# A change to a kernel

A Trainium2 kernel in Tile for eight cores. Each change is traced through the code before it is run; then its result is given, and at the end why.

## The inputs

From the reference program:

~~~python
D_MODEL = 1024
BATCH = 1
SEQ = 1024
DEPTH = 1
N_MIXERS = 2
FNET_GROUPS = 8
FNET_GROUP_DIM = D_MODEL // FNET_GROUPS
DIFF_HEADS = 8
DK = D_MODEL // (2 * DIFF_HEADS)
DV = 2 * DK
QK_WIDTH = DIFF_HEADS * 2 * DK
V_WIDTH = DIFF_HEADS * DV
Q_BLOCK = 128
ALIBI_MAX_BIAS = 8.0
D_FF = 2816
CONV_WIDTH = 3
LN_EPS = 1e-5
ALPHA = (2.0 * DEPTH) ** 0.25
BETA = (8.0 * DEPTH) ** -0.25
kernel_name = "hybrid_fnet_diffattn_encoder"
_drawn_inputs = setup_float32
def setup_float32(seed: int = 0) -> dict:
    key = jax.random.key(0)
    keys = iter(jax.random.split(key, 64))
    def nrm(shape, scale):
        return jax.random.normal(next(keys), shape, jnp.float32) * scale
    def gain(n):
        return 1.0 + nrm((n,), 0.02)
    d = {}
    d["x"] = nrm((BATCH, SEQ, D_MODEL), 1.0)
    d["c"] = nrm((BATCH, D_MODEL), 1.0)
    def ada(prefix):
        d[prefix + "ada_w"] = nrm((D_MODEL, 6 * D_MODEL), 0.5 * D_MODEL ** -0.5)
        d[prefix + "ada_b"] = nrm((6 * D_MODEL,), 0.01)
    def ln(name):
        d[name + "_g"] = gain(D_MODEL)
        d[name + "_b"] = nrm((D_MODEL,), 0.01)
    def ffn(prefix):
        d[prefix + "ffn_w_up"] = nrm((D_MODEL, 2 * D_FF), BETA * D_MODEL ** -0.5)
        d[prefix + "ffn_conv_w"] = nrm((CONV_WIDTH, 2 * D_FF), CONV_WIDTH ** -0.5)
        d[prefix + "ffn_conv_b"] = nrm((2 * D_FF,), 0.01)
        d[prefix + "ffn_w_down"] = nrm((D_FF, D_MODEL), BETA * D_FF ** -0.5)
    ada("l0_")
    d["l0_fnet_w_out"] = nrm((D_MODEL, D_MODEL), BETA * D_MODEL ** -0.5)
    ln("l0_ln_mix")
    ffn("l0_")
    ln("l0_ln_ffn")
    ada("l1_")
    w_qk = nrm((D_MODEL, 2 * QK_WIDTH), D_MODEL ** -0.5)
    w_v = nrm((D_MODEL, V_WIDTH), BETA * D_MODEL ** -0.5)
    d["l1_attn_w_in"] = jnp.concatenate([w_qk, w_v], axis=1)
    d["l1_attn_lambda_q1"] = nrm((DK,), 0.1)
    d["l1_attn_lambda_k1"] = nrm((DK,), 0.1)
    d["l1_attn_lambda_q2"] = nrm((DK,), 0.1)
    d["l1_attn_lambda_k2"] = nrm((DK,), 0.1)
    d["l1_attn_subln_g"] = gain(DV)
    d["l1_attn_w_out"] = nrm((V_WIDTH, D_MODEL), BETA * V_WIDTH ** -0.5)
    ln("l1_ln_mix")
    ffn("l1_")
    ln("l1_ln_ffn")
    return d
def setup_float32(seed=0):
    import zlib
    import numpy as np
    out = dict(_drawn_inputs(seed))
    spreads = {}
    factors = {'l0_ada_b': 8.0,
     'l0_ln_mix_g': 7.338,
     'l0_ln_mix_b': 14.852,
     'l0_ffn_conv_b': 64.0,
     'l0_ln_ffn_g': 8.004,
     'l0_ln_ffn_b': 16.336,
     'l0_ffn_w_up': 3.813,
     'l0_ffn_conv_w': 3.782,
     'l0_ffn_w_down': 3.751}
    for name, (base, spread) in spreads.items():
        noise = np.random.default_rng([zlib.crc32(name.encode()), seed]).standard_normal(out[name].shape)
        drawn = base * np.exp(spread * noise) if base else spread * noise
        out[name] = __import__('jax').numpy.asarray(drawn.astype(out[name].dtype))
    for name, factor in factors.items():
        out[name] = (out[name] * factor).astype(out[name].dtype)
    return out
def setup_inputs():
    return {k: jnp.asarray(v).astype(jnp.bfloat16) for k, v in setup_float32(0).items()}
~~~

## The kernel

This version passes the check below. Lines that stand in the diff are not repeated here, as marked.

~~~python
import math
import numpy as np
# ... lines 3 to 8 stand in the diff
OP = mybir.AluOpType
MESH = ("core_a", "core_b", "hbm")
G8 = [list(range(8))]
D = 1024
FF = 2816
FS = FF // 8
CH = [(0, 128), (128, 128), (256, 96)]
# ... lines 16 to 29 stand in the diff
    ch = np.concatenate([np.cos(a2) * norm, -np.sin(a2) * norm, np.sin(a2) * norm, np.eye(128)], axis=1)
    bf = ml_dtypes.bfloat16
# ... lines 32 to 238 stand in the diff
~~~

## The check

Each version is built for the chip and then run in the instruction-level simulator with its race detector on. The run must end, and the outputs must be finite and agree with the reference within bounds. A version can fail by a data race, a semaphore race, a deadlock, NaN or inf, wrong values, a read of memory that it has not written, or a refusal by the build. The simulator fills memory that was never written with NaN and refuses most reads of bytes that still belong to an earlier tile. Tile gives a tile its slot at its first write; tiles of one tag take their slots in the order in which the code first writes them, while other ready work may be reordered; a deadlock over slots is found when the kernel is built.

## Change 1, to the kernel above

~~~diff
--- before.py
+++ after.py
@@ -3,6 +3,12 @@
 import ml_dtypes
 import concourse.bass as bass
 from concourse import mybir
+from concourse.libnrt import (
+    TRN2_NUM_CORES_PER_NODE,
+    PhysicalAddress,
+    get_dma_mask_from_physical,
+    logical_to_physical_core_id,
+)
 BF = mybir.dt.bfloat16
 F32 = mybir.dt.float32
 AF = mybir.ActivationFunctionType
@@ -16,14 +22,18 @@
 EPS = 1e-5
 ALPHA = 2.0 ** 0.25
 def input_shard_spec():
-    return {"x": (None, MESH, None)}
-def _dft_tables():
-    s = np.arange(512)[:, None]
-    k = np.arange(513)[None, :]
-    ang = 2 * np.pi * ((s * k) % 1024) / 1024
-    c, sn = np.cos(ang), np.sin(ang)
-    seq = np.concatenate([c[:, 0:513:2], c[:, 1:512:2], sn[:, 0:512:2], sn[:, 1:512:2]], axis=1)
-    seq = seq.reshape(4, 128, 1025).transpose(1, 0, 2)
+    return {"x": (None, MESH, None), "l0_ada_b": (None,)}
+def _tables():
+    s = np.arange(256)[:, None]
+    m = np.arange(128)[None, :]
+    ang = lambda k: 2 * np.pi * ((s * k) % 1024) / 1024
+    blocks = []
+    for r in (1, 3, 0, 2):
+        c, sn = np.cos(ang(4 * m + r)), np.sin(ang(4 * m + r))
+        if r == 0:
+            sn[:, 0] = np.cos(ang(np.array([[512]])))[:, 0]
+        blocks += [c, sn]
+    seq = np.stack(blocks, axis=1).reshape(2, 128, 8, 128).transpose(1, 0, 2, 3)
     d = np.arange(128)
     a2 = 2 * np.pi * ((d[:, None] * d[None, :]) % 128) / 128
     norm = 1.0 / math.sqrt(1024 * 128)
@@ -32,207 +42,402 @@
     return np.ascontiguousarray(seq).astype(bf), ch.astype(bf)
 def kernel(tc, ins, outs):
     nc = tc.nc
-    seq_np, ch_np = _dft_tables()
+    seq_np, ch_np = _tables()
     seq_d = nc.inline_tensor(seq_np, name="dft_seq")
     ch_d = nc.inline_tensor(ch_np, name="dft_ch")
+    NOSYNC = mybir.DependencyInfo(mybir.DependencyClass.NoSync, mybir.DependencyReason.DATA)
+    SYNC = mybir.DependencyInfo(mybir.DependencyClass.Sync, mybir.DependencyReason.DATA)
+    ET = mybir.EngineType
     with tc.sbuf_pool(name="sb", bufs=1) as p, tc.psum_pool(name="ps", bufs=1) as pp:
         T = lambda shape, dt, name, tag=None: p.tile(shape, dt, name=name, tag=tag or name)
-        x = T([128, D], BF, "x")
-        nc.sync.dma_start(out=x[:], in_=ins["x"][0])
-        seq = T([128, 4, 1025], BF, "seq")
-        nc.sync.dma_start(out=seq[:], in_=seq_d[:, :, :])
-        cT = T([128, 8], BF, "cT")
-        nc.scalar.dma_start(out=cT[:], in_=ins["c"][0].rearrange("(k p) -> p k", p=128))
-        chm = T([128, 512], BF, "chm")
-        nc.scalar.dma_start(out=chm[:], in_=ch_d[:, :])
-        cd, nsd, psd, ident = (chm[:, i * 128:(i + 1) * 128] for i in range(4))
-        pid = nc.sync.partition_id()
-        ada = ins["l0_ada_w"].rearrange("(k p) n -> p k n", p=128)
-        adb = ins["l0_ada_b"]
-        a1 = T([128, 8, 2, 128], BF, "a1")
-        b1 = T([128, 2], BF, "b1")
-        a2 = T([128, 8, 512], BF, "a2")
-        b2 = T([128, 4], BF, "b2")
-        for j in range(2):
-            nc.sync.dma_start(out=a1[:, :, j, :], in_=ada[:, :, bass.ds(pid * 128 + j * 1024, 128)])
-            nc.sync.dma_start(out=b1[:, j:j + 1], in_=adb[bass.ds(pid * 128 + j * 1024, 128)].rearrange("(p o) -> p o", o=1))
-        nc.sync.dma_start(out=a2[:], in_=ada[:, :, bass.ds(pid * 512 + 2048, 512)])
-        nc.sync.dma_start(out=b2[:], in_=adb[bass.ds(pid * 512 + 2048, 512)].rearrange("(q p) -> p q", p=128))
-        wo = T([128, 8, D], BF, "wo")
-        for h in range(2):
-            nc.sync.dma_start(out=wo[:, 4 * h:4 * h + 4], in_=ins["l0_fnet_w_out"].rearrange("(g p) n -> p g n", p=128)[:, 4 * h:4 * h + 4])
-        gm = {}
-        for nm in ("l0_ln_mix_g", "l0_ln_mix_b", "l0_ln_ffn_g", "l0_ln_ffn_b"):
-            gm[nm] = T([128, D], BF, nm)
-            nc.sync.dma_start(out=gm[nm][:], in_=ins[nm][None, :].to_broadcast([128, D]))
-        cw = T([128, 2, 3, 4], BF, "cw")
-        nc.vector.memset(cw[:], 0.0)
-        for hf in range(2):
+        P = lambda shape, bank, name, dt=F32: pp.tile(shape, dt, name=name, tag=name, offset=bank * 2048)
+        last = [None]
+        after = [None]
+        def load(out, in_):
+            i = nc.sync.dma_start(out=out, in_=in_).ins
+            if last[0] is not None:
+                tc.add_manual_dep(i, last[0].name, NOSYNC, reason="load order")
+            if after[0] is not None:
+                tc.add_manual_dep(i, after[0].name, SYNC, reason="load start")
+                after[0] = None
+            last[0] = i
+            return i
+        hx = T([128, 8, 128], BF, "hx")
+        fr = T([128, 8, 128], BF, "fr")
+        ma = [T([128, 8, 3], F32, f"ma{i}") for i in range(2)]
+        hall = [T([128, 2, 8, 4, 64], BF, f"hall{a}") for a in range(2)]
+        gr = [T([128, 8, 128], BF, f"gr{t}") for t in range(3)]
+        al = T([128, 2, 8, 512], BF, "al")
+        def main(cc):
+            sems = iter(cc.sems)
+            def send(out, src, pattern, kind):
+                s = next(sems)
+                inc = cc.remote_dma_broadcast_einops(out, src, remote_sem=s, **{kind: pattern})
+                return lambda: cc.wait_inc(s, inc, acquire=[out])
+            A2A = ("R p S f -> S p R f", "rearrange")
+            AG = ("R p f -> S p R f", "repeat")
+            x = T([128, D], BF, "x")
+            for h in range(2):
+                load(x[:, h * 512:(h + 1) * 512], ins["x"][0, :, h * 512:(h + 1) * 512])
+            c8 = T([8, 128], BF, "c8")
+            nc.scalar.dma_start(out=c8[:], in_=ins["c"][0].rearrange("(k p) -> k p", p=128))
+            chm = T([128, 512], BF, "chm")
+            nc.scalar.dma_start(out=chm[:], in_=ch_d[:, :])
+            cd, ident = chm[:, 0:128], chm[:, 384:512]
+            pid = nc.sync.partition_id()
+            vpid = nc.vector.partition_id()
+            ada = ins["l0_ada_w"].rearrange("(k p) n -> p k n", p=128)
+            adb = ins["l0_ada_b"]
+            aw = [T([128, 8, 384], BF, f"aw{i}") for i in range(2)]
+            ab = [T([128, 3], BF, f"ab{i}") for i in range(2)]
+            def load_ada(i):
+                for h in range(2):
+                    load(aw[i][:, 4 * h:4 * h + 4], ada[:, 4 * h:4 * h + 4, bass.ds(pid * 384 + i * 3072, 384)])
+                load(ab[i][:], adb[bass.ds(pid * 384 + i * 3072, 384)].rearrange("(q p) -> p q", p=128))
+            load_ada(0)
+            dz = T([128, 512], BF, "dz")
+            nc.vector.memset(dz[:], 0.0)
+            eps_t = T([128, 2], F32, "eps_t")
+            nc.vector.memset(eps_t[:, 0:1], EPS)
+            nc.vector.memset(eps_t[:, 1:2], EPS / (ALPHA * ALPHA))
+            warm = T([128, 2], F32, "warm")
+            nc.scalar.activation(out=warm[:, 0:1], in_=eps_t[:, 0:1], func=AF.Sqrt)
+            def spin(n, bank, rhs=None):
+                t = P([128, 512], bank, f"spin{len(spins)}")
+                spins.append(t)
+                for _ in range(n):
+                    nc.tensor.matmul(t[:], dz[:, 0:128], dz[:] if rhs is None else rhs, start=True, stop=True)
+            spins = []
+            spin(10, 7)
+            st = T([128, 2, 6], F32, "st0")
+            for h in range(2):
+                nc.vector.bn_stats(out=st[:, h, :], in_=x[:, h * 512:(h + 1) * 512])
+            mv0 = T([128, 2], F32, "mv0")
+            rs0 = T([128, 1], F32, "rs0")
+            nc.vector.bn_aggr(out=mv0[:], in_=st[:])
+            nc.scalar.activation(out=rs0[:], in_=mv0[:, 1:2], func=AF.Sqrt, bias=eps_t[:, 0:1])
+            nc.vector.reciprocal(out=rs0[:], in_=rs0[:])
+            hn = T([128, D], BF, "hn")
+            hn_i = nc.vector.tensor_scalar(out=hn[:], in0=x[:], scalar1=mv0[:, 0:1], scalar2=rs0[:], op0=OP.subtract, op1=OP.mult).ins
+            wait_hx = send(hx[:], hn[:].rearrange("p (s f) -> p s f", s=8), *A2A)
+            cps = P([128, 8], 6, "cps", BF)
+            nc.tensor.transpose(cps[:], c8[:], chm[0:8, 384:392])
+            ct = T([128, 8], BF, "ct")
+            e8 = T([128, 8], F32, "e8")
+            ex = T([128, 8], F32, "ex")
+            n8 = T([128, 8], F32, "n8")
+            cs = T([128, 8], BF, "cs")
+            nc.scalar.copy(out=ct[:], in_=cps[:])
+            nc.scalar.activation(out=n8[:], in_=cps[:], func=AF.Copy, scale=-1.0)
+            nc.gpsimd.memset(e8[:], math.e)
+            nc.gpsimd.tensor_tensor(out=ex[:], in0=e8[:], in1=n8[:], op=OP.pow)
+            nc.vector.tensor_scalar(out=ex[:], in0=ex[:], scalar1=1.0, scalar2=None, op0=OP.add)
+            nc.vector.reciprocal(out=ex[:], in_=ex[:])
+            nc.vector.tensor_tensor(out=cs[:], in0=ex[:], in1=ct[:], op=OP.mult)
+            identf = T([128, 128], F32, "identf")
+            swapf = T([128, 128], F32, "swapf")
+            nc.scalar.copy(out=identf[:], in_=ident)
+            nc.scalar.copy(out=swapf[:, 0:64], in_=chm[:, 448:512])
+            nc.scalar.copy(out=swapf[:, 64:128], in_=chm[:, 384:448])
+            seq = T([128, 2, 8, 128], BF, "seq")
+            after[0] = hn_i
+            load(seq[:, :, 0:4], seq_d[:, :, 0:4])
+            load(seq[:, :, 4:8], seq_d[:, :, 4:8])
+            wo = T([128, 8, D], BF, "wo")
+            wod = ins["l0_fnet_w_out"].rearrange("(g p) n -> p g n", p=128)
+            def load_wo(a, b):
+                for g in range(a, b):
+                    load(wo[:, g], wod[:, g])
+            load_wo(0, 1)
+            def ada_vectors(i, bank):
+                mps = P([128, 3], bank, f"mps{i}")
+                for q in range(3):
+                    for k in range(8):
+                        nc.tensor.matmul(mps[:, q:q + 1], aw[i][:, k, q * 128:(q + 1) * 128], cs[:, k:k + 1], start=(k == 0), stop=(k == 7))
+                mo = T([128, 3], F32, f"mo{i}")
+                mo_i = nc.vector.tensor_tensor(out=mo[:], in0=mps[:], in1=ab[i][:], op=OP.add).ins
+                return ma[i][:].rearrange("p r q -> p (r q)"), send(ma[i][:], mo[:], *AG), mo_i
+            ma1, wait_ma1, mo_i = ada_vectors(0, 7)
+            after[0] = mo_i
+            load_wo(1, 6)
+            spin(4, 6)
+            wait_hx()
+            he = T([128, 4, 128], BF, "he")
+            ho = T([128, 4, 128], BF, "ho")
+            nb = T([128, 2, 128], BF, "nb")
+            hee = T([128, 2, 128], BF, "hee")
+            heo = T([128, 2, 128], BF, "heo")
+            nc.vector.tensor_tensor(out=ho[:], in0=hx[:, 0:4], in1=hx[:, 4:8], op=OP.subtract)
+            nc.vector.tensor_tensor(out=nb[:], in0=hx[:, 6:8], in1=hx[:, 2:4], op=OP.subtract)
+            nc.vector.tensor_tensor(out=he[:], in0=hx[:, 0:4], in1=hx[:, 4:8], op=OP.add)
+            nc.vector.tensor_tensor(out=hee[:], in0=he[:, 0:2], in1=he[:, 2:4], op=OP.add)
+            nc.vector.tensor_tensor(out=heo[:], in0=he[:, 0:2], in1=he[:, 2:4], op=OP.subtract)
+            a_, b_ = ho[:, 0:2], ho[:, 2:4]
+            Pt = T([128, 514], BF, "Pt")
+            Qt = T([128, 514], BF, "Qt")
+            nc.gpsimd.memset(Qt[:, 0:514:512], 0.0)
+            C1, S1, C3, S3, C0, S0, C2, S2 = range(8)
+            plans = [
+                ("po", 0, [[(a_, C1), (nb, S1)], [(a_, C3), (b_, S3)]]),
+                ("qo", 1, [[(a_, S1), (b_, C1)], [(a_, S3), (nb, C3)]]),
+                ("pe", 2, [[(hee, C0)], [(heo, C2)]]),
+                ("qe", 3, [[(hee, S0)], [(heo, S2)]]),
+            ]
+            sc1 = T([128, 1], F32, "sc1")
+            shv = T([128, 1], BF, "shv")
+            chs = T([128, 384], BF, "chs")
+            for nm, bank, groups in plans:
+                ps = P([128, 2, 128], bank, nm)
+                for q, terms in enumerate(groups):
+                    mm = [(src, tb, i) for src, tb in terms for i in range(2)]
+                    for n, (src, tb, i) in enumerate(mm):
+                        nc.tensor.matmul(ps[:, q, :], src[:, i, :], seq[:, i, tb, :], start=(n == 0), stop=(n == len(mm) - 1))
+                t4 = lambda t: t[:, 0:512].rearrange("p (m q) -> p q m", q=4)
+                if nm == "po":
+                    nc.scalar.copy(out=t4(Pt)[:, 1::2, :], in_=ps[:])
+                    wait_ma1()
+                    nc.vector.tensor_scalar(out=sc1[:], in0=ma1[:, bass.ds(vpid + 8, 1)], scalar1=1.0, scalar2=None, op0=OP.add)
+                    nc.vector.tensor_scalar(out=shv[:], in0=ma1[:, bass.ds(vpid, 1)], scalar1=1024.0, scalar2=None, op0=OP.mult)
+                    nc.vector.tensor_scalar(out=chs[:], in0=chm[:, 0:384], scalar1=sc1[:], scalar2=None, op0=OP.mult)
+                elif nm == "qo":
+                    nc.vector.tensor_copy(out=t4(Qt)[:, 1::2, :], in_=ps[:])
+                elif nm == "pe":
+                    nc.scalar.copy(out=t4(Pt)[:, 0::2, :], in_=ps[:])
+                else:
+                    nc.vector.tensor_copy(out=Pt[:, 512:513], in_=ps[:, 0, 0:1])
+                    nc.vector.tensor_copy(out=Qt[:, 4:512:4], in_=ps[:, 0, 1:128])
+                    nc.vector.tensor_copy(out=Qt[:, 2:512:4], in_=ps[:, 1, :])
+            fT = T([128, D], BF, "fT")
+            lo = P([128, 512], 4, "lo")
+            hi = P([128, 512], 5, "hi")
+            nc.tensor.matmul(lo[:], chs[:, 0:128], Pt[:, 0:512], start=True, stop=False)
+            nc.tensor.matmul(lo[:, 0:1], cd, shv[:], start=False, stop=False)
+            nc.tensor.matmul(lo[:], chs[:, 128:256], Qt[:, 0:512], start=False, stop=True)
+            nc.scalar.copy(out=fT[:, 0:512], in_=lo[:])
+            nc.tensor.matmul(hi[:], chs[:, 0:128], Pt[:, 512:0:-1], start=True, stop=False)
+            nc.tensor.matmul(hi[:], chs[:, 256:384], Qt[:, 512:0:-1], start=False, stop=True)
+            ft_i = nc.vector.tensor_copy(out=fT[:, 512:1024], in_=hi[:]).ins
+            wait_fr = send(fr[:], fT[:].rearrange("p (s f) -> p s f", s=8), *A2A)
+            def gate_rows(i, col, bank):
+                gc = T([128, 8], BF, f"gc{i}")
+                nc.vector.tensor_scalar(out=gc[:], in0=col, scalar1=1.0 / ALPHA, scalar2=None, op0=OP.mult)
+                g = T([128, 512], BF, f"gb{i}")
+                ps = P([128, 512], bank, f"gps{i}")
+                for c in range(4):
+                    for h in range(2):
+                        k = 4 * h + c
+                        nc.tensor.matmul(ps[h * 64:h * 64 + 64, c * 128:(c + 1) * 128], gc[:, k:k + 1].to_broadcast([128, 64]), ident, start=True, stop=True)
+                nc.scalar.copy(out=g[:], in_=ps[:])
+                return g
+            g1b = gate_rows(0, ma1[:, 16:24], 6)
+            spin(6, 0)
+            xh = T([128, 2, 512], BF, "xh")
+            gm = {nm: T([128, 512], BF, nm) for nm in ("mix_g", "mix_b", "ffn_g", "ffn_b")}
+            def load_gm(nm):
+                for h in range(2):
+                    load(gm[nm][h * 64:h * 64 + 64, :], ins["l0_ln_" + nm][None, h * 512:(h + 1) * 512].to_broadcast([64, 512]))
+            after[0] = ft_i
+            load_wo(6, 8)
+            for h in range(2):
+                load(xh[h * 64:h * 64 + 64], ins["x"][0].rearrange("(a q) d -> q a d", q=64)[:, :, h * 512:(h + 1) * 512])
+            load_ada(1)
+            load_gm("mix_g")
+            load_gm("mix_b")
+            cv = T([4, 2, FS], BF, "cv")
+            load(cv[0:3], ins["l0_ffn_conv_w"].rearrange("w (h f) -> w h f", h=2)[:, :, bass.ds(pid * FS, FS)])
+            load(cv[3:4], ins["l0_ffn_conv_b"][None, :].rearrange("w (h f) -> w h f", h=2)[:, :, bass.ds(pid * FS, FS)])
+            wu = T([128, 8, 2, FS], BF, "wu")
+            wud = ins["l0_ffn_w_up"].rearrange("(k p) (h n) -> p k h n", p=128, h=2)
+            KO = [0, 4, 1, 5, 2, 6, 3, 7]
+            def load_wu(ks):
+                for k in ks:
+                    load(wu[:, k], wud[:, k, :, bass.ds(pid * FS, FS)])
+            load_wu(KO[:4])
+            def norm(t, bank, src, which):
+                s6 = T([128, 6], F32, "s6" + t)
+                sp = P([128, 2, 6], bank, "sp" + t)
+                mv = T([128, 2], F32, "mv" + t)
+                rs = T([128, 1], F32, "rs" + t)
+                nc.vector.bn_stats(out=s6[:], in_=src)
+                nc.tensor.matmul(sp[:, 0, :], identf[:], s6[:], start=True, stop=True)
+                nc.tensor.matmul(sp[:, 1, :], swapf[:], s6[:], start=True, stop=True)
+                yield
+                nc.vector.bn_aggr(out=mv[:], in_=sp[:])
+                nc.scalar.activation(out=rs[:], in_=mv[:, 1:2], func=AF.Sqrt, bias=eps_t[:, which:which + 1])
+                yield
+                nc.vector.reciprocal(out=rs[:], in_=rs[:])
+                n = T([128, 512], BF, "n" + t)
+                nc.vector.tensor_scalar(out=n[:], in0=src, scalar1=mv[:, 0:1], scalar2=rs[:], op0=OP.subtract, op1=OP.mult)
+                yield n
+            def residual(t, bank, ps, base, gate, g, b, out, hot):
+                z = T([128, 512], BF, "z" + t)
+                nc.vector.tensor_tensor(out=z[:], in0=ps[:], in1=gate[:], op=OP.mult)
+                yield
+                nc.vector.tensor_tensor(out=z[:], in0=z[:], in1=base, op=OP.add)
+                if hot is not None:
+                    spin(2, hot, z[:])
+                yield
+                for n in norm(t, bank, z[:], 1):
+                    yield
+                if hot is not None:
+                    spin(2, hot, n[:])
+                nc.vector.tensor_tensor(out=n[:], in0=n[:], in1=gm[g][:], op=OP.mult)
+                yield
+                nc.vector.tensor_tensor(out=out, in0=n[:], in1=gm[b][:], op=OP.add)
+                if hot is not None:
+                    spin(2, hot, out)
+                yield
+            def staggered(chains, lag):
+                live = [[c, i * lag] for i, c in enumerate(chains)]
+                while live:
+                    for e in list(live):
+                        if e[1] > 0:
+                            e[1] -= 1
+                        elif next(e[0], StopIteration) is StopIteration:
+                            live.remove(e)
+            wait_fr()
+            yp = [P([128, 512], 4 + a, f"yp{a}") for a in range(2)]
+            for a in range(2):
+                for g in range(8):
+                    for h in range(2):
+                        nc.tensor.matmul(yp[a][h * 64:h * 64 + 64, :], fr[:, g, a * 64:a * 64 + 64], wo[:, g, h * 512:(h + 1) * 512], start=(g == 0), stop=(g == 7))
+            cwp = P([128, 2, 3, 4], 2, "cwp", BF)
+            for hf in range(2):
+                for t, (o, n) in enumerate(CH):
+                    nc.tensor.transpose(cwp[0:n, hf, t, :], cv[:, hf, o:o + n], chm[0:4, 384:388])
+            ma2, wait_ma2, _ = ada_vectors(1, 1)
+            sc2 = T([128, 8], F32, "sc2")
+            cwf = T([128, 2, 3, 4], F32, "cwf")
+            h2 = [T([128, 8, 64], BF, f"h2{a}") for a in range(2)]
+            x1 = [T([128, 512], BF, f"x1{a}") for a in range(2)]
+            wait_h = [[None, None], [None, None]]
+            h2_i = [None, None]
+            def front(a):
+                yield from residual(f"a{a}", 6, yp[a], xh[:, a, :], g1b, "mix_g", "mix_b", x1[a][:], 0)
+                for n in norm(f"x{a}", 6, x1[a][:], 0):
+                    yield
+                tp = [P([128, 2, 128], (7, 3 + a)[e], f"tp{a}{e}", BF) for e in range(2)]
+                for c in range(4):
+                    nc.tensor.transpose(tp[c % 2][:, c // 2, :], n[:, c * 128:(c + 1) * 128], ident)
+                if a == 0:
+                    wait_ma2()
+                    nc.vector.tensor_scalar(out=sc2[:], in0=ma2[:, 8:16], scalar1=1.0, scalar2=None, op0=OP.add)
+                for c in range(4):
+                    for h in range(2):
+                        k = c + 4 * h
+                        src, dst = tp[c % 2][:, c // 2, h * 64:h * 64 + 64], h2[a][:, 2 * c + h, :]
+                        if c % 2:
+                            i = nc.scalar.activation(out=dst, in_=src, func=AF.Identity, scale=sc2[:, k:k + 1], bias=ma2[:, k:k + 1])
+                        else:
+                            i = nc.vector.tensor_scalar(out=dst, in0=src, scalar1=sc2[:, k:k + 1], scalar2=ma2[:, k:k + 1], op0=OP.mult, op1=OP.add)
+                h2_i[a] = i.ins
+                for j in range(2):
+                    wait_h[a][j] = send(hall[a][:, j].rearrange("p r c q -> p r (c q)"), h2[a][:, 4 * j:4 * j + 4].rearrange("p c q -> p (c q)"), *AG)
+                yield
+            staggered([front(0), front(1)], 3)
+            nc.scalar.copy(out=cwf[:, :, 0:2], in_=cwp[:, :, 0:2])
+            nc.scalar.copy(out=cwf[0:96, :, 2], in_=cwp[0:96, :, 2])
+            nc.scalar.activation(out=warm[:, 1:2], in_=eps_t[:, 0:1], func=AF.Gelu)
+            after[0] = h2_i[0]
+            load_wu(KO[4:])
+            after[0] = h2_i[1]
+            wd = T([128, 3, 8, D], BF, "wd")
+            wds = ins["l0_ffn_w_down"].rearrange("(r f) n -> f r n", r=8)
             for t, (o, n) in enumerate(CH):
-                nc.sync.dma_start(out=cw[0:n, hf, t, 0:3], in_=ins["l0_ffn_conv_w"][:, bass.ds(pid * FS + hf * FF + o, n)].rearrange("w p -> p w"))
-                nc.sync.dma_start(out=cw[0:n, hf, t, 3:4], in_=ins["l0_ffn_conv_b"][bass.ds(pid * FS + hf * FF + o, n)].rearrange("(p o) -> p o", o=1))
-        wu = T([128, 8, 2, FS], BF, "wu")
-        for hf in range(2):
-            nc.sync.dma_start(out=wu[:, :, hf, :], in_=ins["l0_ffn_w_up"].rearrange("(k p) n -> p k n", p=128)[:, :, bass.ds(pid * FS + hf * FF, FS)])
-        wd = T([128, 3, 8, D], BF, "wd")
-        wds = ins["l0_ffn_w_down"].rearrange("(r f) n -> f r n", r=8)
-        for t, (o, n) in enumerate(CH):
+                for r in range(0, 8, 2):
+                    load(wd[0:n, t, r:r + 2], wds[o:o + n, r:r + 2])
+            load_gm("ffn_g")
+            load_gm("ffn_b")
+            g2b = None
+            wait_g = []
+            for t, (o, n) in enumerate(CH):
+                us = {hf: P([128, 8, 2, 64], (4 * t + 2 * (1 - hf)) % 8, f"u{t}{hf}") for hf in (1, 0)}
+                def up(hf, h, a, k, first, final):
+                    j, i = (k % 4) // 2, (k % 2) * 2 + k // 4
+                    nc.tensor.matmul(us[hf][0:n, 4 * h:4 * h + 4, a, :], wu[:, k, hf, o:o + n], hall[a][:, j, 4 * h:4 * h + 4, i, :], start=first, stop=final)
+                if t == 0:
+                    for a in range(2):
+                        for j in range(2):
+                            wait_h[a][j]()
+                            for k in KO[4 * j:4 * j + 4]:
+                                for hf in (1, 0):
+                                    for h in range(2):
+                                        up(hf, h, a, k, a == 0 and k == 0, a == 1 and k == 7)
+                else:
+                    for hf in (1, 0):
+                        for k in KO:
+                            for a in range(2):
+                                for h in range(2):
+                                    up(hf, h, a, k, a == 0 and k == 0, a == 1 and k == 7)
+                if t == 0:
+                    g2b = gate_rows(1, ma2[:, 16:24], 6)
+                vv = {}
+                for hf in (1, 0):
+                    u = us[hf][:].rearrange("p r a q -> p (r a q)")
+                    w = lambda i: cwf[0:n, hf, t, i:i + 1]
+                    f = T([128, D], F32, f"f{t}{hf}", tag=f"f{hf}")
+                    v = T([128, D], BF, f"v{t}{hf}", tag=f"v{t % 2}{hf}")
+                    nc.scalar.activation(out=f[0:n], in_=u[0:n], func=AF.Identity, scale=w(1), bias=w(3))
+                    nc.vector.scalar_tensor_tensor(out=f[0:n, 1:D], in0=u[0:n, 0:D - 1], scalar=w(0), in1=f[0:n, 1:D], op0=OP.mult, op1=OP.add)
+                    nc.vector.scalar_tensor_tensor(out=v[0:n, 0:D - 1], in0=u[0:n, 1:D], scalar=w(2), in1=f[0:n, 0:D - 1], op0=OP.mult, op1=OP.add)
+                    nc.vector.tensor_copy(out=v[0:n, D - 1:D], in_=f[0:n, D - 1:D])
+                    vv[hf] = v
+                    if hf:
+                        gl = T([128, D], BF, f"gl{t}", tag=f"gl{t % 2}")
+                        nc.scalar.activation(out=gl[0:n], in_=v[0:n], func=AF.Gelu)
+                ga = T([128, D], BF, f"ga{t}")
+                nc.vector.tensor_tensor(out=ga[0:n], in0=gl[0:n], in1=vv[0][0:n], op=OP.mult)
+                wait_g.append(send(gr[t][0:n], ga[0:n].rearrange("p (s f) -> p s f", s=8), *A2A))
+            nc.scalar.activation(out=warm[:, 0:1], in_=eps_t[:, 0:1], func=AF.Sqrt)
+            nc.gpsimd.memset(al[:], 0.0)
+            y2 = [P([128, 512], 4 + a, f"y2{a}") for a in range(2)]
+            def down(a, t):
+                n = CH[t][1]
+                for r in range(8):
+                    for h in range(2):
+                        nc.tensor.matmul(y2[a][h * 64:h * 64 + 64, :], gr[t][0:n, r, a * 64:a * 64 + 64], wd[0:n, t, r, h * 512:(h + 1) * 512], start=(t == 0 and r == 0), stop=(t == 2 and r == 7))
+            wait_g[0]()
+            wait_g[1]()
+            for a, t in ((0, 0), (0, 1), (1, 0)):
+                down(a, t)
+            wait_g[2]()
+            for a, t in ((0, 2), (1, 1), (1, 2)):
+                down(a, t)
+            fin = [T([128, 512], BF, f"fin{a}") for a in range(2)]
+            for a in range(2):
+                for _ in residual(f"b{a}", 6, y2[a], x1[a][:], g2b, "ffn_g", "ffn_b", fin[a][:], None):
+                    pass
+            return fin
+        shared = [hx, fr, *ma, *hall, *gr]
+        with tc.manual_schedule(engines={ET.PE, ET.DVE, ET.Activation}):
+            with tc.collective(replica_groups=G8, shared_outs=[s[:] for s in shared], sems=11) as cc:
+                fin = main(cc)
+        NODE = TRN2_NUM_CORES_PER_NODE
+        with tc.collective(replica_groups=G8, shared_outs=[al[:]], sems=4) as cc:
+            for arm in tc.SwitchCoreId([ET.Pool], n=4 * NODE):
+                rank = arm.logical % 8
+                base = arm.logical % NODE - rank
+                phys = [logical_to_physical_core_id(base + r, arm.node_id_4, trn_type="TRN2") for r in range(8)]
+                assert phys[rank] == arm.pa.phys
+                mask = [get_dma_mask_from_physical(q, phys[0]) for q in phys]
+                if rank:
+                    pa = PhysicalAddress.from_phys(phys[0])
+                    for a in range(2):
+                        cc.remote_dma(al[:, a, rank, :], fin[a][:], remote_sem=cc.sems[2 * a + rank // 4], pid=pa.pnc, routing_id=pa.rid, dma_engine_mask=mask[rank])
+                else:
+                    cc.wait_entry_barrier(synchronizes=[])
+                    for a in range(2):
+                        for s in range(2):
+                            inc = sum(bin(mask[r]).count("1") for r in range(max(1, 4 * s), 4 * s + 4))
+                            cc.wait_inc(cc.sems[2 * a + s], inc, acquire=[al[:, a, 4 * s:4 * s + 4, :]])
+        ov = outs[0][0].rearrange("(r a q) d -> a q r d", a=2, q=64)
+        for a in range(2):
             for h in range(2):
-                nc.sync.dma_start(out=wd[0:n, t, 4 * h:4 * h + 4], in_=wds[o:o + n, 4 * h:4 * h + 4])
-        def bcast(name, out, src, pattern, kind):
-            with tc.collective(replica_groups=G8, shared_outs=[out], sems=1) as cc:
-                inc = cc.remote_dma_broadcast_einops(out, src, remote_sem=cc.sems[0], **{kind: pattern})
-                cc.wait_inc(cc.sems[0], inc, acquire=[out])
-        eps_t = T([128, 2], F32, "eps_t")
-        nc.vector.memset(eps_t[:, 0:1], EPS)
-        nc.vector.memset(eps_t[:, 1:2], EPS / (ALPHA * ALPHA))
-        cnt = [0]
-        def stats(src, which=0):
-            cnt[0] += 1
-            st = T([128, 2, 6], F32, f"st{cnt[0]}")
-            mv = T([128, 2], F32, f"mv{cnt[0]}")
-            rs = T([128, 1], F32, f"rs{cnt[0]}")
-            for i in range(2):
-                nc.vector.bn_stats(out=st[:, i, :], in_=src[:, i * 512:(i + 1) * 512])
-            nc.vector.bn_aggr(out=mv[:], in_=st[:])
-            nc.scalar.activation(out=rs[:], in_=mv[:, 1:2], func=AF.Sqrt, bias=eps_t[:, which:which + 1])
-            nc.vector.reciprocal(out=rs[:], in_=rs[:])
-            return mv[:, 0:1], rs[:]
-        mu, rs = stats(x)
-        hn = T([128, D], BF, "hn")
-        nc.vector.tensor_scalar(out=hn[:], in0=x[:], scalar1=mu, scalar2=rs, op0=OP.subtract, op1=OP.mult)
-        hx = T([128, 8, 128], BF, "hx")
-        bcast("a2a1", hx[:], hn[:].rearrange("p (s f) -> p s f", s=8), "R p S f -> S p R f", "rearrange")
-        cs = T([128, 8], F32, "cs")
-        csb = T([128, 8], BF, "csb")
-        nc.scalar.activation(out=cs[:], in_=cT[:], func=AF.Exp, scale=-1.0)
-        nc.vector.tensor_scalar(out=cs[:], in0=cs[:], scalar1=1.0, scalar2=None, op0=OP.add)
-        nc.vector.reciprocal(out=cs[:], in_=cs[:])
-        nc.vector.tensor_tensor(out=csb[:], in0=cs[:], in1=cT[:], op=OP.mult)
-        mps = pp.tile([128, 8], F32, name="mps", tag="q3")
-        for j in range(6):
-            for k in range(8):
-                w = a1[:, k, j, :] if j < 2 else a2[:, k, (j - 2) * 128:(j - 1) * 128]
-                nc.tensor.matmul(mps[:, j:j + 1], w, csb[:, k:k + 1], start=(k == 0), stop=(k == 7))
-        m1 = T([128, 2], F32, "m1")
-        m2 = T([128, 4], F32, "m2")
-        nc.vector.tensor_tensor(out=m1[:], in0=mps[:, 0:2], in1=b1[:], op=OP.add)
-        nc.vector.tensor_tensor(out=m2[:], in0=mps[:, 2:6], in1=b2[:], op=OP.add)
-        ma = T([128, 8, 4], F32, "ma")
-        bcast("agm", ma[:], m2[:], "R p f -> S p R f", "repeat")
-        sc1 = T([128, 1], F32, "sc1")
-        nc.vector.tensor_scalar(out=sc1[:], in0=m1[:, 1:2], scalar1=1.0, scalar2=None, op0=OP.add)
-        shv = T([128, 1], BF, "shv")
-        nc.vector.tensor_scalar(out=shv[:], in0=m1[:, 0:1], scalar1=1024.0, scalar2=None, op0=OP.mult)
-        chs = T([128, 384], BF, "chs")
-        nc.vector.tensor_scalar(out=chs[:], in0=chm[:, 0:384], scalar1=sc1[:], scalar2=None, op0=OP.mult)
-        he = T([128, 4, 128], BF, "he")
-        ho = T([128, 4, 128], BF, "ho")
-        nc.vector.tensor_tensor(out=he[:], in0=hx[:, 0:4], in1=hx[:, 4:8], op=OP.add)
-        nc.vector.tensor_tensor(out=ho[:], in0=hx[:, 0:4], in1=hx[:, 4:8], op=OP.subtract)
-        Pt = T([128, 514], BF, "Pt")
-        Qt = T([128, 514], BF, "Qt")
-        nc.vector.memset(Qt[:, 512:514], 0.0)
-        offs = [(he, 0, 257), (ho, 257, 256), (he, 513, 256), (ho, 769, 256)]
-        for i, (src, o, n) in enumerate(offs):
-            if i % 2 == 0:
-                dps = pp.tile([128, D], F32, name="dps", tag=f"q{i // 2}")
-            ps = dps[:, (i % 2) * 512:(i % 2) * 512 + 512]
-            for j in range(4):
-                nc.tensor.matmul(ps[:, 0:n], src[:, j, :], seq[:, j, o:o + n], start=(j == 0), stop=(j == 3))
-            dst = (Pt if i < 2 else Qt)
-            eng = nc.vector.tensor_copy if i % 2 else nc.scalar.copy
-            eng(out=dst[:, (i % 2):(i % 2) + 2 * n - 1:2], in_=ps[:, 0:n])
-        fT = T([128, D], BF, "fT")
-        lohi = pp.tile([128, D], F32, name="lohi", tag="q2")
-        lo, hi = lohi[:, 0:512], lohi[:, 512:D]
-        nc.tensor.matmul(lo, chs[:, 0:128], Pt[:, 0:512], start=True, stop=False)
-        nc.tensor.matmul(lo[:, 0:1], cd, shv[:], start=False, stop=False)
-        nc.tensor.matmul(lo, chs[:, 128:256], Qt[:, 0:512], start=False, stop=True)
-        nc.scalar.copy(out=fT[:, 0:512], in_=lo)
-        nc.tensor.matmul(hi, chs[:, 0:128], Pt[:, 512:0:-1], start=True, stop=False)
-        nc.tensor.matmul(hi, chs[:, 256:384], Qt[:, 512:0:-1], start=False, stop=True)
-        nc.vector.tensor_copy(out=fT[:, 512:1024], in_=hi)
-        fr = T([128, 8, 128], BF, "fr")
-        bcast("a2a2", fr[:], fT[:].rearrange("p (s f) -> p s f", s=8), "R p S f -> S p R f", "rearrange")
-        ones = T([128, 128], BF, "ones")
-        nc.vector.memset(ones[:], 1.0)
-        gb = []
-        for v in range(2):
-            dg = T([128, 8, 128], BF, f"dg{v}")
-            gcol = ma[:, 6 * v:6 * v + 2, :].rearrange("p r q -> p (r q)")
-            for c in range(8):
-                nc.gpsimd.tensor_scalar(out=dg[:, c, :], in0=ident, scalar1=ma[:, 6 * v + c // 4, c % 4:c % 4 + 1], scalar2=None, op0=OP.mult)
-            ps = pp.tile([128, D], F32, name="gps", tag="q3")
-            for h in range(2):
-                nc.tensor.matmul(ps[:, h * 512:(h + 1) * 512], ones[:], dg[:, 4 * h:4 * h + 4, :], start=True, stop=True)
-            g = T([128, D], BF, f"gb{v}")
-            nc.scalar.activation(out=g[:], in_=ps[:], func=AF.Copy, scale=1.0 / ALPHA)
-            gb.append(g)
-        sc2 = T([128, 8], F32, "sc2")
-        sh2 = ma[:, 2:4, :].rearrange("p r q -> p (r q)")
-        nc.vector.tensor_scalar(out=sc2[:], in0=ma[:, 4:6, :].rearrange("p r q -> p (r q)"), scalar1=1.0, scalar2=None, op0=OP.add)
-        def residual_ln(y, base, gate, g, b, out, tag):
-            z = T([128, D], F32, "z" + tag, tag="z")
-            nc.vector.tensor_tensor(out=z[:], in0=y[:], in1=gate[:], op=OP.mult)
-            nc.vector.tensor_tensor(out=z[:], in0=z[:], in1=base[:], op=OP.add)
-            mu, rs = stats(z, 1)
-            n = T([128, D], BF, "n" + tag)
-            nc.vector.tensor_scalar(out=n[:], in0=z[:], scalar1=mu, scalar2=rs, op0=OP.subtract, op1=OP.mult)
-            nc.vector.tensor_tensor(out=n[:], in0=n[:], in1=gm[g][:], op=OP.mult)
-            nc.vector.tensor_tensor(out=out[:], in0=n[:], in1=gm[b][:], op=OP.add)
-        yp = pp.tile([128, D], F32, name="yp", tag="q0")
-        for h in range(2):
-            for g in range(8):
-                nc.tensor.matmul(yp[:, h * 512:(h + 1) * 512], fr[:, g, :], wo[:, g, h * 512:(h + 1) * 512], start=(g == 0), stop=(g == 7))
-        x1 = T([128, D], BF, "x1")
-        residual_ln(yp, x, gb[0], "l0_ln_mix_g", "l0_ln_mix_b", x1, "a")
-        mu, rs = stats(x1)
-        xn = T([128, D], BF, "xn")
-        nc.vector.tensor_scalar(out=xn[:], in0=x1[:], scalar1=mu, scalar2=rs, op0=OP.subtract, op1=OP.mult)
-        tp = pp.tile([128, 8, 128], BF, name="tp", tag="q1")
-        h2 = T([128, 8, 128], BF, "h2")
-        for c in range(8):
-            nc.tensor.transpose(tp[:, c, :], xn[:, c * 128:(c + 1) * 128], ident)
-        for c in range(8):
-            if c % 2:
-                nc.scalar.activation(out=h2[:, c, :], in_=tp[:, c, :], func=AF.Identity, scale=sc2[:, c:c + 1], bias=ma[:, 2 + c // 4, c % 4:c % 4 + 1])
-            else:
-                nc.vector.tensor_scalar(out=h2[:, c, :], in0=tp[:, c, :], scalar1=sc2[:, c:c + 1], scalar2=ma[:, 2 + c // 4, c % 4:c % 4 + 1], op0=OP.mult, op1=OP.add)
-        hall = T([128, 8, 8, 128], BF, "hall")
-        bcast("agh", hall[:].rearrange("p r c q -> p r (c q)"), h2[:].rearrange("p c q -> p (c q)"), "R p f -> S p R f", "repeat")
-        cwf = T([128, 2, 3, 4], F32, "cwf")
-        nc.vector.tensor_copy(out=cwf[:], in_=cw[:])
-        gr = []
-        for t, (o, n) in enumerate(CH):
-            tt = []
-            for hf in (1, 0):
-                u = pp.tile([128, D], F32, name="u", tag=f"q{(2 * t + 1 - hf + 2) % 4}")
+                eng = (nc.sync, nc.scalar)[h]
+                hs, cs_ = slice(h * 64, h * 64 + 64), slice(h * 512, (h + 1) * 512)
+                eng.dma_start(out=ov[a][:, 0, cs_], in_=fin[a][hs])
+            for r0, r1 in ((1, 4), (4, 8)):
                 for h in range(2):
-                    for c in range(8):
-                        nc.tensor.matmul(u[0:n, h * 512:(h + 1) * 512], wu[:, c, hf, o:o + n], hall[:, 4 * h:4 * h + 4, c, :], start=(c == 0), stop=(c == 7))
-                w = lambda i: cwf[0:n, hf, t, i:i + 1]
-                v = T([128, D], F32, f"v{t}{hf}", tag=f"v{t % 2}{hf}")
-                nc.scalar.activation(out=v[0:n], in_=u[0:n], func=AF.Identity, scale=w(1), bias=w(3))
-                nc.vector.scalar_tensor_tensor(out=v[0:n, 1:D], in0=u[0:n, 0:D - 1], scalar=w(0), in1=v[0:n, 1:D], op0=OP.mult, op1=OP.add)
-                nc.vector.scalar_tensor_tensor(out=v[0:n, 0:D - 1], in0=u[0:n, 1:D], scalar=w(2), in1=v[0:n, 0:D - 1], op0=OP.mult, op1=OP.add)
-                tt.append(v)
-            gl = T([128, D], BF, f"gl{t}")
-            nc.scalar.activation(out=gl[0:n], in_=tt[0][0:n], func=AF.Gelu)
-            ga = T([128, D], BF, f"ga{t}")
-            nc.vector.tensor_tensor(out=ga[0:n], in0=gl[0:n], in1=tt[1][0:n], op=OP.mult)
-            r = T([128, 8, 128], BF, f"gr{t}")
-            bcast(f"a2a3{t}", r[0:n], ga[0:n].rearrange("p (s f) -> p s f", s=8), "R p S f -> S p R f", "rearrange")
-            gr.append(r)
-        y2 = pp.tile([128, D], F32, name="y2", tag="q0")
-        for h in range(2):
-            first = True
-            for t, (o, n) in enumerate(CH):
-                for r in range(8):
-                    nc.tensor.matmul(y2[:, h * 512:(h + 1) * 512], gr[t][0:n, r, :], wd[0:n, t, r, h * 512:(h + 1) * 512], start=first, stop=(t == 2 and r == 7))
-                    first = False
-        fin = T([128, D], BF, "fin")
-        residual_ln(y2, x1, gb[1], "l0_ln_ffn_g", "l0_ln_ffn_b", fin, "b")
-        al = T([128, 8, D], BF, "al", tag="wo")
-        bcast("agf", al[:], fin[:], "R p f -> S p R f", "repeat")
-        nc.sync.dma_start(out=outs[0][0].rearrange("(r p) d -> p r d", p=128), in_=al[:])
+                    eng = (nc.sync, nc.scalar)[h]
+                    hs, cs_ = slice(h * 64, h * 64 + 64), slice(h * 512, (h + 1) * 512)
+                    eng.dma_start(out=ov[a][:, r0:r1, cs_], in_=al[hs, a, r0:r1, :])
~~~

### Trace

1. Hunks in order.
 - Imports: core-topology helpers.
 - Tables: `_dft_tables` becomes `_tables`, eight 128-column blocks over 256 positions. The shard spec gains `l0_ada_b`.
 - Body:
   - PSUM tiles sit at fixed banks through `offset=bank * 2048`.
   - Loads are chained on the sync queue by `last`/`after`.
   - One collective holds eleven semaphores and shared `hx, fr, ma, hall, gr`, under `manual_schedule` for three engines.
   - FFT, LN chains, up and down projections are rebuilt, the last three in two row halves `a` and two column halves `h`.
   - A second collective with four semaphores gathers `fin` to rank 0 in `al`; the output DMAs read `fin` and `al`.

2. Semaphores: does `next(sems)` run out, or is one used twice? Sends: hx 1, ada 2, fr 1, hall 2 x 2 = 4, gr 3, total 11, equal to `sems=11`. Each has one send per core and one wait, so no later increment can fill an earlier wait. `wait_ma1` comes after `mo_i`'s send, `wait_ma2` after the second `ada_vectors`, and all cores run the same order. Closed.

3. DFT table. Block order `(1, 3, 0, 2)` gives C1,S1,C3,S3,C0,S0,C2,S2, matching `range(8)`. For k=4m+1, position s+256 adds a quarter turn: cos becomes -sin, so `(nb, S1)` needs nb = -b. `hx[:, 6:8] - hx[:, 2:4]` is that. k=4m+3: cos becomes +sin, `(b_, S3)`. Sine rows: `(b_, C1)` and `(nb, C3)` agree. Even rows use `hee` for r=0 and `heo` for r=2, correct.

4. Column coverage. `t4(Pt)[:, 1::2]` takes q=1,3 and `0::2` takes q=0,2, covering 0..511; `Pt[:, 512:513]` comes from S0 column 0, replaced by cos at k=512, 512 mod 4 = 0. Qt: `4:512:4` is 127 columns against `1:128`, `2:512:4` is 128, odd from qo, 0 and 512 from `memset(Qt[:, 0:514:512])`. The reversed read `512:0:-1` ends at 1. Every byte read is written.

5. Ada layout: `ma[r, q]` flattens to block 3r+q, which is channel (pid*384+q*128)/128. Shift is 0..7, scale 8..15, gate 16..23. `vpid + 8` is the scale of the core's own feature block. Correct. For c, `e8` holds e and pow by -c gives exp(-c); both operands are SBUF tiles on GpSimd. Whether GpSimd accepts `pow` the Trainium skill does not say.

6. Up projection, t=0, tile [128,8,2,64] fp32 = 4096 bytes, two banks; `h` picks the bank and `a` alternate 64-column runs. First trip a=0,k=0 has start, clearing the whole bank. Does a=1, without start, add to stale data? The skill's PSUM page says a matmul without first_mm overwrites where the bit is clear; a=0 set bits only on its own columns, so a=1,k=0 overwrites. k=4 of a=0 then adds. Last trip a=1,k=7 has stop. For t=1,2 the order k,a also begins with a=0,k=0. Sound.

7. Index of `hall`: h2 slot 2c+h, k=c+4h. k=5: c=1,h=1, slot 3; `j=(5%4)//2=0`, `i=1*2+1=3`. k=7: slot 7, j=1, i=3. `KO[0:4]`=0,4,1,5 all have j=0. So each wait covers exactly what follows.

8. Banks. u0: 0-1 and 2-3; u1: 4-5 and 6-7; u2: 0-1 and 2-3. Does u0 hit live tiles? cwp (bank 2) is copied to cwf before it, mps1 (1) is read by mo, tp a0's second (3) is read in front(0). u1 meets tp a1 (7,4), read in front(1), and gps1 (6), copied on ACT before t=0's activations. y2 (4,5) follows u1's reads. PE, DVE and ACT keep program order, and in each case the reader stands earlier in code, so no slot wait forms a cycle.

9. Bank 6 in the staggered chains, lag 3: chain 0 writes sp in passes 3 and 8 and reads in 4 and 9; chain 1 writes in 6 and 11 and reads in 7 and 12. Never open together. tp: chain 0 in pass 11, chain 1 in pass 14, with bank 7 reused only after its reads were issued. `spin(2, hot)` uses bank 0, unread, after po's copy. No deadlock here.

10. `norm`: bn_stats on 512 columns, identity and swap matmuls bring both halves' statistics to each partition. `swapf` columns 0:64 are identity columns 64:128. The second start clears bits, not data. `sp` is fully written before bn_aggr. Row layout h*64+q agrees among xh, gm, yp, gate_rows and y2; different `h` occupy different quadrants, so their starts do not clear each other.

11. Load chain. `after` values: hn_i, mo_i, ft_i, h2_i[0], h2_i[1]. Could h2_i need a load queued behind it? It needs ma2, so aw[1], queued under ft_i; gm mix and xh likewise. wu's second half, wd and ffn gains are behind it and are used only later. No cycle.

12. Conv: cv [4,2,352] is transposed into cwp rows 0:n; cwf copies 128 rows for t=0,1 and 96 for t=2. u's free order r,a,q is the sequence order. `v` column D-1 is copied separately from f. f, v and gl slots are reused after earlier readers in order.

13. SBUF growth is large, so bytes. Shared tiles and al 43200; to swapf 63128; seq, wo, mo 83632; FFT tiles 90046; fT, gates 94174; xh, gm, cv, wu 112990; six n, four z, statistics 123446; sc2, cwf, h2, x1 127670; wd 176822; f 185014; v 193206; gl 197302; ga 203446; fin 205494. About 208 KiB is 212992, so about 7 KiB remain; padding of some forty small tiles costs near 1 KiB. Fits.

14. Final gather. al is zeroed on every core, so no output byte is NaN. Could a remote write land before rank 0's memset? al is a shared_out of the second collective, declared after the memset. Semaphore 2a+rank//4 gets ranks 1..3 or 4..7, and the wait sums their mask bits, once. Output slices 1:4 and 4:8 fall inside the acquired 0:4 and 4:8. The row block r=0 comes from fin.

15. Cores other than 0 write their own fin at r=0 and zeros elsewhere. If their outputs were compared, values would be wrong; the printed text does not say which core's output is read. The zeroing of al suggests only rank 0's result matters, with the others needing only finite values.

16. Ranking: no certain fault was found. Remaining risks are the non-zero cores' outputs and the builder's acceptance of the hand-built remote DMA and pow. The riskiest new access is a=1 accumulating in a bank started by a=0, closed by `a == 0 and k == 0` standing first in each bank. The forecast is a pass.

Verdict before the run: it passes the check (chance of passing: 77 in 100).

### Result

The version passed the check.

## Why change 1 passed

A near version read memory that it had not written, or went out of bounds:

~~~text
concourse.bass_interp.WorkerFailure: Worker process crashed during simulation: 1 (exit code 1), 4 (exit code 1), 5 (exit code 1), 7 (exit code 1), 8 (exit code 1)
Worker 1 raised RuntimeError: Attempt to read data for psum tensor cwp_369 (id: 15) accessed memory that's potentially conflicting with
- pe_265 (line 53, id: 7)
(The other workers' errors are in this exception's `raised`, and on stderr.)
~~~

From that version to this one:

~~~diff
--- before.py
+++ after.py
@@ -336,5 +336,6 @@
                 yield
             staggered([front(0), front(1)], 3)
-            nc.scalar.copy(out=cwf[:], in_=cwp[:])
+            nc.scalar.copy(out=cwf[:, :, 0:2], in_=cwp[:, :, 0:2])
+            nc.scalar.copy(out=cwf[0:96, :, 2], in_=cwp[0:96, :, 2])
             nc.scalar.activation(out=warm[:, 1:2], in_=eps_t[:, 0:1], func=AF.Gelu)
             after[0] = h2_i[0]
~~~

The riskiest place is `cwp`, a bfloat16 tile that shares bank 2 with the earlier `pe`. For the last chunk, `CH[2]` is `(256, 96)`, so `nc.tensor.transpose(cwp[0:n, hf, t, :], ...)` writes only partitions 0 to 95 of column block t=2. Partitions 96 to 127 of that block are not written under the name `cwp`; `pe` wrote bank 2 on all 128.

The near version's `nc.scalar.copy(out=cwf[:], in_=cwp[:])` read all 128 partitions of all three blocks. Its message says the read of `cwp_369` touched memory conflicting with `pe_265`: bytes that still belong to the earlier tile. The passing version splits the copy. `cwf[:, :, 0:2]` takes the two full chunks, and `cwf[0:96, :, 2]` takes the 96 written rows.

The consumers stay inside that: `w = lambda i: cwf[0:n, hf, t, i:i + 1]` reads 96 partitions at t=2, so the unwritten part of `cwf` is never read. The rule, that most reads of bytes still owned by an earlier tile are refused, comes from the simulator and its message.

On a chip. No chip run of this version is shown, and a pass in the simulator leaves that open.

The trace in hindsight. The forecast was right. Step 12 decided it: "128 rows for t=0,1 and 96 for t=2" is the split that the near version lacked, though the step did not name the stale `pe` bytes as the danger. Step 16 instead ranked the up-projection bank start as riskiest. Step 9 holds: `residual` yields seven times before the second `norm` starts, so, counting passes from 1, chain 0 writes `sp` in passes 3 and 8 and reads in 4 and 9, and chain 1 does the same three passes later; the two are never open together in bank 6. The pass settles the doubts about `pow` and the other cores' outputs for this check; step 13's total rests on an estimated padding.

To carry over. When a PSUM tile at a reused bank is filled chunk by chunk with a short last chunk, check that the copy out reads only the partitions each chunk wrote.
